# A change to a kernel

A Trainium2 kernel in Tile for eight cores. Each change is traced through the code before it is run; then its result is given, and at the end why.

## The inputs

From the reference program:

~~~python
D_MODEL = 2048
BATCH = 1
SEQ = 512
DEPTH = 1
DEC_BATCH = 1
DEC_SEQ = 256
PAST_LEN = 128
MIX_WIDTH = D_MODEL
F_WIDTH = MIX_WIDTH // 2
F_GROUPS = 8
F_CH = F_WIDTH // F_GROUPS
A_WIDTH = MIX_WIDTH - F_WIDTH
HEAD_DIM = 64
N_Q_HEADS = A_WIDTH // HEAD_DIM
N_KV_HEADS = 4
GQA_GROUP = N_Q_HEADS // N_KV_HEADS
KV_WIDTH = N_KV_HEADS * HEAD_DIM
IN_WIDTH = F_WIDTH + A_WIDTH + 2 * KV_WIDTH
WINDOW = 128
BLOCK = 128
ROPE_THETA = 10000.0
D_FF = 4 * D_MODEL
EPS = 1e-6
NEG_INF = -1e30
kernel_name = "hymba_fnet_swa_encoder"
_drawn_inputs = setup_float32
def setup_float32(seed: int = 0) -> dict:
    key = jax.random.key(0)
    ks = jax.random.split(key, 16)
    f32 = jnp.float32
    nrm = lambda k, shape, s: jax.random.normal(k, shape, f32) * s
    return {
        'x_prompt': nrm(ks[0], (BATCH, SEQ, D_MODEL), 1.0),
        'x_sample': nrm(ks[1], (DEC_BATCH, DEC_SEQ, D_MODEL), 1.0),
        'ln_mix_g': 1.0 + nrm(ks[2], (DEPTH, D_MODEL), 0.02),
        'w_in': nrm(ks[3], (DEPTH, D_MODEL, IN_WIDTH), D_MODEL ** -0.5),
        'w_fourier': nrm(ks[4], (DEPTH, F_GROUPS, F_CH, F_CH), F_CH ** -0.5),
        'attn_sink': nrm(ks[5], (DEPTH, N_Q_HEADS), 0.5),
        'out_norm_fourier_g': 1.0 + nrm(ks[6], (DEPTH, F_WIDTH), 0.02),
        'out_norm_attn_g': 1.0 + nrm(ks[7], (DEPTH, A_WIDTH), 0.02),
        'w_out': nrm(ks[8], (DEPTH, MIX_WIDTH, D_MODEL), MIX_WIDTH ** -0.5),
        'ln_mlp_g': 1.0 + nrm(ks[9], (DEPTH, D_MODEL), 0.02),
        'w_up': nrm(ks[10], (DEPTH, D_MODEL, D_FF), D_MODEL ** -0.5),
        'w_down': nrm(ks[11], (DEPTH, D_FF, D_MODEL), D_FF ** -0.5),
        'ln_final_g': 1.0 + nrm(ks[12], (D_MODEL,), 0.02),
    }
def setup_float32(seed=0):
    import zlib
    import numpy as np
    out = dict(_drawn_inputs(seed))
    spreads = {}
    factors = {'attn_sink': 8.0,
     'out_norm_fourier_g': 5.141,
     'out_norm_attn_g': 5.351,
     'ln_mlp_g': 3.671,
     'ln_final_g': 2.914}
    for name, (base, spread) in spreads.items():
        noise = np.random.default_rng([zlib.crc32(name.encode()), seed]).standard_normal(out[name].shape)
        drawn = base * np.exp(spread * noise) if base else spread * noise
        out[name] = __import__('jax').numpy.asarray(drawn.astype(out[name].dtype))
    for name, factor in factors.items():
        out[name] = (out[name] * factor).astype(out[name].dtype)
    return out
def setup_inputs():
    return {k: jnp.asarray(v).astype(jnp.bfloat16) for k, v in setup_float32(0).items()}
~~~

## The kernel

This version passes the check below. Parts that the changes do not touch are left out, as marked.

~~~python
import contextlib
import ml_dtypes
import numpy as np
import concourse.bass as bass
from concourse import mybir
BF = mybir.dt.bfloat16
F32 = mybir.dt.float32
ALU = mybir.AluOpType
ACT = mybir.ActivationFunctionType
AX = mybir.AxisListType
D = 2048
EPS = 1e-6
ALL8 = ("core_a", "core_b", "hbm")
def input_shard_spec():
    return {
        "w_up": (None, None, ALL8),
        "w_down": (None, ALL8, None),
        "w_out": (None, None, ALL8),
        "w_fourier": (None, ALL8, None, None),
        "attn_sink": (None, ALL8),
        "out_norm_fourier_g": (None, ALL8),
        "out_norm_attn_g": (None, ALL8),
        "ln_mlp_g": (None, ALL8),
    }
def _tables():
    j = np.arange(512)
    ang = 2.0 * np.pi * (np.outer(j, j) % 512) / 512.0
    cs = np.stack([np.cos(ang), np.sin(ang)])
    cs = cs.reshape(2, 4, 128, 512).transpose(2, 0, 1, 3)
    c = np.arange(128)
    ang = 2.0 * np.pi * (np.outer(c, c) % 128) / 128.0
    cc = np.stack([np.cos(ang), np.sin(ang)], axis=1)
    inv = 1.0 / (10000.0 ** (np.arange(0, 64, 2, dtype=np.float32) / 64))
    a = np.arange(512, dtype=np.float32)[None, :] * np.tile(inv, 4)[:, None].astype(np.float32)
    rope = np.stack([np.cos(a), np.sin(a)], axis=1)
    r = np.zeros((64, 64), np.float32)
    for m in range(32):
        r[m + 32, m] = -1.0
        r[m, m + 32] = 1.0
    rot = np.zeros((128, 128), np.float32)
    rot[:64, :64] = r
    rot[64:, 64:] = r
    kdup = np.zeros((128, 128), np.float32)
    kdup[:64, :64] = np.eye(64)
    kdup[:64, 64:] = np.eye(64)
    krot = np.zeros((128, 128), np.float32)
    krot[:64, :64] = r
    krot[:64, 64:] = r
    ident = np.eye(128)
    i, jj = np.arange(128)[:, None], np.arange(128)[None, :]
    mprev = np.where(jj >= i, 0.0, -1e30)
    mnext = np.where(jj <= i, 0.0, -1e30)
    small = np.concatenate([ident, rot, kdup, krot, mprev, mnext, cc.reshape(128, 256)], axis=1)
    blk = (i % 16 == jj % 16).astype(np.float32)
    b = ml_dtypes.bfloat16
    return cs.reshape(128, -1).astype(b), rope.reshape(128, -1).astype(b), small.astype(b), blk
class Plan:
    LAT = {"pe": 0.2, "dve": 0.2, "act": 0.2, "pool": 0.25, "dma": 1.9, "net": 1.0, "evt": 0.0}
    def __init__(self, pools):
        self.pools, self.tasks, self.writers, self.readers = pools, [], {}, {}
    def add(self, eng, dur, fn, r=(), w=(), al=None, pri=50):
        engs = eng if isinstance(eng, dict) else {eng: dur}
        i, deps = len(self.tasks), set()
        for key in r:
            deps.update(self.writers.get(key, ())[-1:])
        for key in w:
            deps.update(self.readers.get(key, ()))
            deps.update(self.writers.get(key, ())[-1:])
        for key in r:
            self.readers.setdefault(key, []).append(i)
        for key in w:
            self.writers.setdefault(key, []).append(i)
            if key not in r:
                self.readers[key] = [] if al is None else self.readers.get(key, [])
        self.tasks.append(dict(i=i, engs=engs, fn=fn, deps=deps, al=al, r=list(r), w=list(w), pri=pri))
    def run(self, alloc):
        tasks = self.tasks
# ... lines 78 to 89 left out
        ready = {i for i, n in pend.items() if n == 0}
        res = lambda e: "dma" if e == "net" else e
        while ready:
            cand = []
            for i in ready:
                t = tasks[i]
                base = 0.0
                if t["al"]:
                    pool, keys = t["al"][0], t["al"][1:]
                    h = hist[pool] + list(keys)
                    us = [u for n in range(len(h) - len(keys), len(h)) if n >= self.pools[pool] for u in users[h[n - self.pools[pool]]]]
                    if any(u not in done for u in us):
                        continue
                    base = max([done[u] + 0.2 for u in us] + [0.0])
                best = None
                for e, d in t["engs"].items():
                    st = max(base, free.get(res(e), 0.0)) if e != "evt" else 0.0
                    for dep in t["deps"]:
                        de = unit[dep]
# ... lines 109 to 133 left out
def kernel(tc, ins, outs):
    nc = tc.nc
    G = [list(range(8))]
# ... lines 137 to 142 left out
    SEQ = {
        "S": dict(x=ins["x_sample"], N=256, nt=2, out=outs[1], dft=1.0 / np.sqrt(256.0 * 128.0)),
        "P": dict(x=ins["x_prompt"], N=512, nt=4, out=outs[0], dft=1.0 / 256.0),
    }
    with contextlib.ExitStack() as es:
        cp = es.enter_context(tc.sbuf_pool(name="const", bufs=1))
        st = es.enter_context(tc.sbuf_pool(name="stat", bufs=1))
        npool = {"tp": 2, "mm": 2, "sm": 3, "op": 1}
        pp = {n: es.enter_context(tc.psum_pool(name="p" + n, bufs=b)) for n, b in npool.items()}
        PS = {}
        def alloc(pool, key):
            if pool == "tp":
                PS[key] = pp[pool].tile([128, 8, 128], BF, name="ps_" + key, tag="tp")
            else:
                PS[key] = pp[pool].tile([128, 512], F32, name="ps_" + key, tag=pool)
        def ctile(shape, name, dt=BF):
            return cp.tile(shape, dt, name=name)
        def stile(shape, name, dt=F32):
            return st.tile(shape, dt, name=name)
        small = ctile([128, small_np.shape[1]], "small")
        ident, rot, kdup, krot, mprev, mnext = (small[:, i * 128 : (i + 1) * 128] for i in range(6))
        cc = small[:, 768:1024]
        blk = ctile([128, 128], "blk", F32)
        wout = ctile([128, 16, 256], "wout")
        wup = ctile([128, 16, 1024], "wup")
        wdn = ctile([128, 8, D], "wdn")
        part = ctile([128, 3, D], "part")
        gT = ctile([128, 16], "gT", F32)
        g_ownf = ctile([128, 4], "g_own", F32)
        grow = ctile([16, 128], "grow")
        grow2 = ctile([4, 128], "grow2")
        gfin = ctile([128, 256], "gfin")
        sink = ctile([128, 2], "sink")
        sinkf = ctile([128, 2], "sinkf", F32)
        nsink = ctile([128, 2], "nsink", F32)
        ones = ctile([128, 128], "ones")
        mhalf = ctile([128, 8], "mhalf", F32)
        uT = ctile([128, 8, 512], "uT")
        relu = ctile([128, 2, 512], "relu")
        wf = ctile([128, 128], "wf")
        cw = ctile([128, 256], "cw")
        prob = ctile([128, 2, 2, 384], "prob")
        pT = ctile([128, 2, 6, 128], "pT")
        dgm = ctile([128, 8, 128], "dgm")
        Rm = ctile([128, 2, 512], "Rm", F32)
        w1 = ctile([128, 512], "w1", F32)
        w2 = ctile([128, 2, 256], "w2", F32)
        w2f = w2[:].rearrange("p a n -> p (a n)")
        osb = ctile([128, 2, 256], "osb")
        junk2 = ctile([128, 256], "junk2")
        def views(buf, i0, *sizes):
            flat = buf[:].rearrange("p a n -> p (a n)")
            o = i0 * D
            out = []
            for n in sizes:
                out.append(flat[:, o : o + n])
                o += n
            return out
        cs = wdn[:, 0:2, :].rearrange("p a n -> p (a n)").rearrange("p (a c n) -> p a c n", a=2, c=4)
        win = wdn[:, 2:5, :].rearrange("p a n -> p (a n)").rearrange("p (c n) -> p c n", c=16)
        ropet, R1S, R1P = views(wdn, 5, 1024, 256, 512)
        rope = ropet.rearrange("p (a n) -> p a n", a=2)
        z0P, z1P, z2P, z0S, z1S = views(wdn, 6, 512, 512, 512, 256, 256)
        z2S, qS, kS, qP, kP, vS = views(wdn, 7, 256, 256, 256, 512, 512, 128)
        (vP,) = views(wdn, 5, 256) if False else (ctile([128, 256], "vP")[:],)
        abS, abP, ofS, oaS = views(part, 0, 512, 1024, 256, 256)
        ofP, oaP, t1P, t2P = views(part, 1, 512, 512, 512, 512)
        t1S, t2S, sq0P, sq1P, sq0S, sq1S = views(part, 2, 256, 256, 512, 512, 256, 256)
        B = dict(R1S=R1S, R1P=R1P, z0P=z0P, z1P=z1P, z2P=z2P, z0S=z0S, z1S=z1S, z2S=z2S, qS=qS, kS=kS, qP=qP, kP=kP, vS=vS, vP=vP,
                 abS=abS, abP=abP, ofS=ofS, oaS=oaS, ofP=ofP, oaP=oaP, t1P=t1P, t2P=t2P, t1S=t1S, t2S=t2S,
                 sq0P=sq0P, sq1P=sq1P, sq0S=sq0S, sq1S=sq1S)
        for k, q in SEQ.items():
            N, nt = q["N"], q["nt"]
            q["W"] = 2 * N + 2 * nt
            q["xT"] = ctile([128, 16, N], "xT" + k)
            q["mix"] = ctile([128, q["W"]], "mix" + k)
            q["mg"] = ctile([128, 8, q["W"]], "mg" + k)
            q["x1g"] = ctile([128, 2, N], "x1g" + k)
            q["x1"] = ctile([128, 2, N], "x1" + k)
            q["hg"] = ctile([128, 8, 2, N], "hg" + k)
            q["x1n"] = ctile([128, nt, 256], "x1n" + k)
            q["x1f"] = ctile([128, nt, 256], "x1f" + k)
            q["r2"] = stile([128, nt], "r2" + k)
            q["ss"] = stile([128, nt], "ss" + k)
            q["r1"] = stile([128, nt], "r1" + k)
            q["rm"] = stile([128, 2 * nt], "rm" + k)
            fx = q["hg"][:].rearrange("p r c n -> p (r c n)")
            fm = q["mg"][:].rearrange("p r n -> p (r n)")
            fu = wup[:].rearrange("p c n -> p (c n)")
            q["ga"] = [fx[:, i * D : (i + 1) * D] for i in range(nt)]
            q["rs"] = [fm[:, i * D : (i + 1) * D] for i in range(nt)]
            q["xo"] = xo = 0 if k == "S" else 2
            q["xt"] = [fu[:, (i + xo) * D : (i + xo + 1) * D] for i in range(nt)]
        shared = []
        for k, q in SEQ.items():
            shared += [q["mg"][:], q["hg"][:], q["x1f"][:]]
        cc_ctx = es.enter_context(tc.collective(replica_groups=G, shared_outs=shared, sems=19))
        sem_i = [0]
        def bcast(dst, src, **kw):
            sem = cc_ctx.sems[sem_i[0]]
            sem_i[0] += 1
            inc = cc_ctx.remote_dma_broadcast_einops(dst, src, remote_sem=sem, **kw)
            cc_ctx.wait_inc(sem, inc, acquire=[dst])
        nc.vector.memset(ones[:], 1.0)
        nc.vector.memset(mhalf[:], -0.5)
        warm = stile([128, 2], "warm")
        nc.scalar.dma_start(out=small[:, 0:128], in_=small_d[:, 0:128])
        nc.scalar.dma_start(out=grow[:], in_=ins["ln_mix_g"][0, :].rearrange("(c p) -> c p", p=128))
        nc.scalar.activation(warm[:], mhalf[:, 0:2], ACT.Exp)
        nc.gpsimd.dma_start(out=grow2[0:1, :], in_=ins["out_norm_fourier_g"][0:1, :])
        nc.gpsimd.dma_start(out=grow2[1:2, :], in_=ins["out_norm_attn_g"][0:1, :])
        nc.gpsimd.dma_start(out=grow2[2:4, :], in_=ins["ln_mlp_g"][0, :].rearrange("(c p) -> c p", p=128))
        nc.gpsimd.dma_start(out=sink[:], in_=ins["attn_sink"][0:1, :].to_broadcast([128, 2]))
        nc.gpsimd.dma_start(out=wf[:], in_=ins["w_fourier"][0, 0, :, :])
        P = Plan(npool)
        add = P.add
        w_in = ins["w_in"]
        kv = pid // 2
        wsrc = w_in[0, :, :].rearrange("(c p) n -> p c n", p=128)
        SYNC = mybir.DependencyInfo(mybir.DependencyClass.Sync, mybir.DependencyReason.DATA)
        chainl = []
        def spaced(dma):
            chainl.append(dma)
            if len(chainl) > 2:
                tc.add_manual_dep(dma.ins, chainl[-3].ins.name, SYNC, reason="spaced loads")
        def copy(e, dst, src):
            (nc.vector.tensor_copy if e == "dve" else nc.scalar.copy)(dst, src)
        def mulc(e, dst, src, ap):
            if e == "dve":
                nc.vector.tensor_scalar(dst, src, ap, None, ALU.mult)
            else:
                nc.scalar.mul(dst, src, ap)
        def tt(dst, a, b, op=ALU.mult):
            nc.vector.tensor_tensor(dst, a, b, op)
        def load(dur, dst, src, w, pri=0):
            add("dma", dur, lambda e: nc.sync.dma_start(out=dst, in_=src), w=w, pri=pri)
        def load_x(k, t):
            q = SEQ[k]
            load(1.58, q["xt"][t], q["x"][0, t * 128 : (t + 1) * 128, :], [f"wu{t + q['xo']}"])
        def load_win(lo, n, src0, name, dur):
            load(dur, win[:, :, lo : lo + n], wsrc[:, :, bass.ds(src0, n)], [f"{name}{c}" for c in range(4)])
        load_x("S", 0)
        load_x("S", 1)
        load_win(128, 128, pid * 128 + 1024, "w1c", 2.9)
        add("dma", 2.9, lambda e: (nc.sync.dma_start(out=win[:, :, 256:320], in_=wsrc[:, :, bass.ds(kv * 64 + 2048, 64)]),
                                   nc.sync.dma_start(out=win[:, :, 320:384], in_=wsrc[:, :, bass.ds(kv * 64 + 2304, 64)])),
            w=[f"w2c{c}" for c in range(4)], pri=0)
        load(0.7, small[:, 128:], small_d[:, 128:], ["small"])
# ... lines 291 to 297 left out
        load(3.2, wout[:], ins["w_out"][0, :, :].rearrange("(c p) n -> p c n", p=128), ["wout"])
        add("dma", 0.2, lambda e: nc.sync.dma_start(out=blk[:], in_=blk_d[:, :]), w=["blk"], pri=1)
        def rstd(name, dst, dkey, src, skey, n, width, pri):
            t = stile([128, width], "t" + name)
            add("dve", 0.08, lambda e: nc.vector.tensor_scalar(t[:], src, 1.0 / n, EPS, ALU.mult, ALU.add), r=skey, w=["t" + name], pri=pri)
            add("pool", 0.4 + 0.15 * width, lambda e: nc.gpsimd.tensor_tensor(dst, t[:], mhalf[:, 0:width], ALU.pow), r=["t" + name], w=[dkey], pri=pri)
        def trans_x(k, t, pri):
            q = SEQ[k]
            xt, xk = q["xt"][t], f"wu{t + q['xo']}"
            for h in range(2):
                key = f"tp{k}{t}{h}"
                def mm(e, h=h, key=key):
                    for c in range(8):
                        nc.tensor.transpose(PS[key][:, c, :], xt[:, (8 * h + c) * 128 : (8 * h + c + 1) * 128], ident)
                add("pe", 0.55, mm, r=[xk], w=[key], al=("tp", key), pri=pri)
                add({"dve": 0.6, "act": 0.9}, 0, lambda e, h=h, key=key: copy(e, q["xT"][:, 8 * h : 8 * h + 8, t * 128 : (t + 1) * 128], PS[key][:]), r=[key], w=[f"xT{k}{h}{t}"], pri=pri)
            junk = uT[:, 0:4, :].rearrange("p c n -> p (c n)")
            add("act", 1.9, lambda e: nc.scalar.activation(junk, xt, ACT.Square, accum_out=q["ss"][:, t : t + 1]), r=[xk], w=[f"ss{k}{t}"], pri=pri + 1)
        def diag(dst, r, n):
            i_ = ident.rearrange("p (o n) -> p o n", o=1).to_broadcast([128, n, 128])
            r_ = r.rearrange("p (j o) -> p j o", o=1).to_broadcast([128, n, 128])
            tt(dst, i_, r_)
        def stat_x(k, pri):
            q = SEQ[k]
            N, nt = q["N"], q["nt"]
            rstd("r1" + k, q["r1"][:], "r1" + k, q["ss"][:], [f"ss{k}{t}" for t in range(nt)], D, nt, pri)
            add("dve", 0.06 + 0.0011 * N, lambda e: diag(dgm[:, 0:nt, :], q["r1"][:], nt), r=["r1" + k], w=["dgm"], pri=pri)
            key = "r" + k
            add("pe", 0.0005 * N, lambda e: nc.tensor.matmul(PS[key][:, 0:N], lhsT=ones[:], rhs=dgm[:, 0:nt, :], start=True, stop=True), r=["dgm"], w=[key], al=("sm", key), pri=pri)
            add({"dve": 0.06 + 0.00105 * N, "act": 0.08 + 0.0008 * N}, 0, lambda e: copy(e, B["R1" + k], PS[key][:, 0:N]), r=[key], w=["R1" + k], pri=pri)
        def event(t, key):
            add("evt", t, lambda e: None, w=[key])
        def scale_win(m, pri, engs):
            for g in range(4):
                def f(e, g=g):
                    if e == "pool":
                        w = win[:, 4 * g : 4 * g + 4, m * 128 : (m + 1) * 128]
                        gb = gT[:, 4 * g : 4 * g + 4].rearrange("p (c o) -> p c o", o=1).to_broadcast([128, 4, 128])
                        nc.gpsimd.tensor_tensor(w, w, gb, ALU.mult)
                    else:
                        for c in range(4 * g, 4 * g + 4):
                            w = win[:, c, m * 128 : (m + 1) * 128]
                            mulc(e, w, w, gT[:, c : c + 1])
                add(engs, 0, f, r=["gT", f"w{m}c{g}"], w=[f"w{m}c{g}"], pri=pri)
        def channel_dft():
            for a in range(2):
                key = f"cw{a}"
                add("pe", 0.1, lambda e, a=a, key=key: nc.tensor.matmul(PS[key][:, 0:128], lhsT=cc[:, a * 128 : (a + 1) * 128], rhs=wf[:], start=True, stop=True), r=["start2", "small"], w=[key], al=("sm", key), pri=6)
                add("act", 0.16, lambda e, a=a, key=key: nc.scalar.mul(cw[:, a * 128 : (a + 1) * 128], PS[key][:, 0:128], 1.0 if a == 0 else -1.0), r=[key], w=["cw"], pri=6)
        def zproj(k, m, pri):
            q = SEQ[k]
            N, nt = q["N"], q["nt"]
            key = f"z{m}{k}p"
            for g in range(4):
                def f(e, g=g):
                    for c in range(4 * g, 4 * g + 4):
                        nc.tensor.matmul(PS[key][:, 0:N], lhsT=win[:, c, m * 128 : (m + 1) * 128], rhs=q["xT"][:, c, :], start=(c == 0), stop=(c == 15))
                add("pe", 4 * 0.0005 * N, f, r=[f"w{m}c{g}"] + [f"xT{k}{g // 2}{t}" for t in range(nt)], w=[key], al=("mm", key) if g == 0 else None, pri=pri)
            add("dve", 0.06 + 0.00106 * N, lambda e: tt(B[f"z{m}{k}"], PS[key][:, 0:N], B["R1" + k]), r=[key, "R1" + k], w=[f"z{m}{k}"], pri=pri)
        def sumsq(k, src, skey, slot, pri):
            q = SEQ[k]
            N, nt = q["N"], q["nt"]
            sq, key = B[f"sq{slot}{k}"], f"ss{slot}{k}"
            add("dve", 0.06 + 0.00055 * N, lambda e: tt(sq, src, src), r=[skey], w=[f"sq{slot}{k}"], pri=pri)
            def f(e):
                for t in range(nt):
                    nc.tensor.matmul(PS[key][:, t : t + 1], lhsT=sq[:, t * 128 : (t + 1) * 128], rhs=ones[:, 0:1], start=True, stop=True)
            add("pe", 0.03 * nt, f, r=[f"sq{slot}{k}"], w=[key], al=("sm", key), pri=pri)
            add("dve", 0.07, lambda e: nc.vector.tensor_copy(q["mix"][:, 2 * N + slot * nt : 2 * N + (slot + 1) * nt], PS[key][:, 0:nt]), r=[key], w=[f"mix{slot}s{k}"], pri=pri)
        def fourier(k, pri):
            q = SEQ[k]
# ... lines 369 to 371 left out
            for t in range(0, nt, 2):
                key = f"ab{k}{t}"
                def f(e, t=t, key=key):
                    for i in range(2):
                        nc.tensor.matmul(PS[key][:, i * 256 : (i + 1) * 256], lhsT=zf[:, (t + i) * 128 : (t + i + 1) * 128], rhs=cw[:], start=True, stop=True)
                add("pe", 0.25, f, r=["z0" + k, "cw"], w=[key], al=("mm", key), pri=pri)
                add({"act": 0.48, "dve": 0.6}, 0, lambda e, t=t, key=key: copy(e, ab[:, t : t + 2, :].rearrange("p t n -> p (t n)"), PS[key][:]), r=[key], w=[f"ab{k}s{t}"], pri=pri)
# ... lines 379 to 381 left out
                def f(e, t0=t):
                    for t in (t0, t0 + 1):
                        for a in range(2):
                            rhs = cs[:, a, t, 0 : 512 : step] if step > 1 else cs[:, a, t, :]
                            nc.tensor.matmul(PS[key][:, 0:N], lhsT=ab[:, t, a * 128 : (a + 1) * 128], rhs=rhs, start=(t == 0 and a == 0), stop=(a == 1 and t == nt - 1))
# ... lines 387 to 396 left out
            def combine(o, plain, pkey, rkey, big2):
                add("dve", big2, lambda e: tt(t2, plain(), rope[:, 0, 0:N]), r=[pkey, "rope"], w=["t2" + k], pri=pri)
                add("dve", big, lambda e: tt(t1, PS[rkey][:, 0:N], rope[:, 1, 0:N]), r=[rkey, "rope"], w=["t1" + k], pri=pri)
                add("dve", bf, lambda e: tt(B[o + k], t1, t2, ALU.add), r=["t1" + k, "t2" + k], w=[o + k], pri=pri)
# ... lines 401 to 408 left out
            def f(e):
                for t in range(nt):
                    nc.tensor.transpose(PS["pv" + k][:, t, 0:64], zkv[64:128, t * 128 : (t + 1) * 128], ident[64:128, 64:128])
            add("pe", 0.06 * nt, f, r=["z2" + k], w=["pv" + k], al=("tp", "pv" + k), pri=pri)
            add({"act": 0.1 + 0.05 * nt, "dve": 0.1 + 0.05 * nt}, 0, lambda e: copy(e, v, PS["pv" + k][:, 0:nt, 0:64]), r=["pv" + k], w=["v" + k], pri=pri)
        def attention(k, pri):
# ... lines 415 to 417 left out
            for b in range(nt):
# ... lines 419 to 426 left out
                def f(e, i=i, b=b, lo=lo, hi=hi, nk=nk):
                    for h in range(2):
                        key = f"s{i}{h}"
                        hp = slice(64 * h, 64 * h + 64)
                        sc = PS[key]
                        nc.tensor.matmul(sc[:, 0:nk], lhsT=qr[hp, b * 128 : (b + 1) * 128], rhs=kr[hp, lo * 128 : (hi + 1) * 128], start=True, stop=False)
                        if lo < b:
                            nc.tensor.matmul(sc[:, 0:128], lhsT=ident, rhs=mprev, start=False, stop=(hi == b))
                        if hi > b:
                            nc.tensor.matmul(sc[:, nk - 128 : nk], lhsT=ident, rhs=mnext, start=False, stop=True)
# ... lines 437 to 440 left out
                def fn(e, mx=mx, negm=negm, es_=es_):
                    nc.vector.scalar_tensor_tensor(negm[:], mx[:], -0.125, nsink[:], ALU.mult, ALU.min)
                    tt(es_[:], negm[:], sinkf[:], ALU.add)
# ... lines 444 to 448 left out
                def fd(e, den=den, rec=rec, sums=sums, es_=es_):
                    tt(den[:], sums[:], es_[:], ALU.add)
                    nc.vector.reciprocal(rec[:], den[:])
                add("dve", 0.3, fd, r=["es" + i, f"sum{i}0", f"sum{i}1"], w=["rec" + i], pri=pri)
                def fp(e, pr=pr, rec=rec, nk=nk):
                    for h in range(2):
                        nc.vector.tensor_scalar(pr[:, h, 0:nk], pr[:, h, 0:nk], rec[:, h : h + 1], None, ALU.mult)
                add("dve", 0.14 + 0.001 * nk, fp, r=["rec" + i, pk + "0", pk + "1"], w=[pk + "0", pk + "1"], pri=pri)
                key = "pt" + i
                def ft(e, pr=pr, nb=nb, key=key):
                    for h in range(2):
                        for j in range(nb):
                            nc.tensor.transpose(PS[key][:, h * nb + j, :], pr[:, h, j * 128 : (j + 1) * 128], ident)
                add("pe", 0.15 * nb, ft, r=[pk + "0", pk + "1"], w=[key], al=("tp", key), pri=pri)
                add({"act": 0.08 + 0.2 * nb, "dve": 0.06 + 0.14 * nb}, 0, lambda e, pt_sb=pt_sb, nb=nb, key=key: copy(e, pt_sb[:, 0 : 2 * nb, :], PS[key][:, 0 : 2 * nb, :]), r=[key], w=[ptk], pri=pri)
                def fv(e, pt_sb=pt_sb, nb=nb, lo=lo, b=b):
                    for h in range(2):
                        for j in range(nb):
                            nc.tensor.matmul(PS["ops" + k][64 * h : 64 * h + 64, b * 128 : (b + 1) * 128], lhsT=v[:, lo + j, :], rhs=pt_sb[:, h * nb + j, :], start=(j == 0), stop=(j == nb - 1))
                add("pe", 0.14 * nb, fv, r=[ptk, "v" + k], w=["ops" + k], al=("op", "ops" + k) if b == 0 else None, pri=pri)
            oa = B["oa" + k]
            add("act", 0.08 + 0.0008 * N, lambda e: nc.scalar.copy(oa, PS["ops" + k][:, 0:N]), r=["ops" + k], w=["oa" + k], pri=pri)
            sumsq(k, oa, "oa" + k, 1, pri)
            add({"dve": 0.06 + 0.0004 * N, "act": 0.08 + 0.0008 * N}, 0, lambda e: mulc(e, q["mix"][:, N : 2 * N], oa, g_ownf[:, 1:2]), r=["oa" + k, "g_own"], w=["mix1" + k], pri=pri)
        def send_mix(k):
            q = SEQ[k]
            add("net", 0.0115 * q["N"], lambda e: bcast(q["mg"][:], q["mix"][:], repeat="R p n -> S p R n"), r=[f"mix0{k}", f"mix1{k}", f"mix0s{k}", f"mix1s{k}"], w=["mg" + k], pri=0)
        def outproj(k, pri):
            q = SEQ[k]
            N, nt, mg = q["N"], q["nt"], q["mg"]
            ss = stile([128, 2 * nt], "ssm" + k)
            add("dve", 0.14, lambda e: nc.vector.tensor_reduce(ss[:], mg[:, :, 2 * N : 2 * N + 2 * nt].rearrange("p r j -> p j r"), AX.X, ALU.add), r=["mg" + k], w=["ssm" + k], pri=pri)
            rstd("rm" + k, q["rm"][:], "rm" + k, ss[:], ["ssm" + k], 1024, 2 * nt, pri)
            add("dve", 0.06 + 0.0011 * 2 * N, lambda e: diag(dgm[:, 0 : 2 * nt, :], q["rm"][:], 2 * nt), r=["rm" + k], w=["dgm"], pri=pri)
            for a in range(2):
                key = f"R{a}{k}"
                add("pe", 0.0005 * N, lambda e, a=a, key=key: nc.tensor.matmul(PS[key][:, 0:N], lhsT=ones[:], rhs=dgm[:, a * nt : (a + 1) * nt, :], start=True, stop=True), r=["dgm"], w=[key], al=("sm", key), pri=pri)
                add({"act": 0.08 + 0.0008 * N, "dve": 0.06 + 0.00105 * N}, 0, lambda e, a=a, key=key: copy(e, Rm[:, a, 0:N], PS[key][:, 0:N]), r=[key], w=[f"Rm{a}"], pri=pri)
            big = 0.06 + 0.00106 * N
            t = [w1[:, 0:N], w2f[:, 0:N]]
            for c in range(2):
                for a in range(2):
                    key = f"w{c}{a}{k}"
                    for g in range(2):
                        def f(e, a=a, g=g, key=key, c=c):
                            for rr in range(4 * g, 4 * g + 4):
                                nc.tensor.matmul(PS[key][:, 0:N], lhsT=wout[:, a * 8 + rr, c * 128 : (c + 1) * 128], rhs=mg[:, rr, a * N : (a + 1) * N], start=(rr == 0), stop=(rr == 7))
                        add("pe", 4 * 0.0005 * N, f, r=["mg" + k, "wout"], w=[key], al=("mm", key) if g == 0 else None, pri=pri)
                    add("dve", big, lambda e, a=a, key=key: tt(t[a], PS[key][:, 0:N], Rm[:, a, 0:N]), r=[key, f"Rm{a}"], w=[f"wt{a}"], pri=pri)
                    if a == 0:
                        add("dve", big, lambda e, c=c: tt(t[0], t[0], q["xT"][:, bass.ds(pid * 2 + c, 1), :].rearrange("p o n -> p (o n)"), ALU.add), r=["wt0"], w=["wt0"], pri=pri)
                add("dve", big, lambda e, c=c: tt(q["x1"][:, c, :], t[0], t[1], ALU.add), r=["wt0", "wt1"], w=[f"x1{k}{c}"], pri=pri)
                add({"dve": 0.06 + 0.0004 * N}, 0, lambda e, c=c: mulc(e, q["x1g"][:, c, :], q["x1"][:, c, :], g_ownf[:, 2 + c : 3 + c]), r=[f"x1{k}{c}"], w=[f"x1g{k}{c}"], pri=pri)
            add("net", 0.0115 * N, lambda e: bcast(q["hg"][:], q["x1g"][:], repeat="R p c n -> S p R c n"), r=[f"x1g{k}0", f"x1g{k}1"], w=["hg" + k], pri=0)
        def x1nat(k, pri):
            q = SEQ[k]
            nt = q["nt"]
            key = "n" + k
            def f(e):
                for t in range(nt):
                    for c in range(2):
                        nc.tensor.transpose(PS[key][:, 2 * t + c, :], q["x1"][:, c, t * 128 : (t + 1) * 128], ident)
            add("pe", 0.15 * nt, f, r=[f"x1{k}0", f"x1{k}1"], w=[key], al=("tp", key), pri=pri)
            add({"dve": 0.06 + 0.14 * nt, "act": 0.08 + 0.2 * nt}, 0, lambda e: copy(e, q["x1n"][:].rearrange("p t n -> p (t n)"), PS[key][:, 0 : 2 * nt, :].rearrange("p t n -> p (t n)")), r=[key], w=["x1n" + k], pri=pri)
            add("net", 0.2 * nt, lambda e: bcast(q["x1f"][:], q["x1n"][:], rearrange="R (S t) b n -> S (R t) b n", sizes=dict(S=8)), r=["x1n" + k, "hg" + k], w=["x1f" + k], pri=1)
            ss, t_ = stile([128, nt], "ss2" + k), stile([128, nt], "tr2" + k)
            def fs(e):
                for t in range(nt):
                    nc.scalar.activation(junk2[:], q["x1f"][:, t, :], ACT.Square, accum_out=ss[:, t : t + 1])
            add("act", 0.35 * nt, fs, r=["x1f" + k], w=["ss2" + k], pri=pri + 5)
            add("pe", 0.1, lambda e: nc.tensor.matmul(PS["r2" + k][:, 0:nt], lhsT=blk[:], rhs=ss[:], start=True, stop=True), r=["ss2" + k], w=["r2p" + k], al=("sm", "r2" + k), pri=pri)
            def fr(e):
                nc.vector.tensor_scalar(t_[:], PS["r2" + k][:, 0:nt], 1.0 / D, EPS, ALU.mult, ALU.add)
                nc.vector.reciprocal(q["r2"][:], t_[:])
            add("dve", 0.3, fr, r=["r2p" + k, "r2" + k], w=["r2v" + k], pri=pri)
        def up(k, pri):
            q = SEQ[k]
            N = q["N"]
            for m in range(8):
                key = f"u{m}{k}"
                for g in range(4):
                    def f(e, g=g, m=m, key=key):
                        for c in range(4 * g, 4 * g + 4):
                            nc.tensor.matmul(PS[key][:, 0:N], lhsT=wup[:, c, m * 128 : (m + 1) * 128], rhs=q["hg"][:, c // 2, c % 2, :], start=(c == 0), stop=(c == 15))
                    add("pe", 4 * 0.0005 * N, f, r=["hg" + k, f"wu{2 * g}", f"wu{2 * g + 1}"], w=[key], al=("mm", key) if g == 0 else None, pri=pri)
                a = relu[:, m % 2, 0:N]
                add("act", 0.08 + 0.0008 * N, lambda e, a=a, key=key: nc.scalar.activation(a, PS[key][:, 0:N], ACT.Relu), r=[key], w=[f"relu{m % 2}"], pri=pri - 10)
                add("dve", 0.06 + 0.00055 * N, lambda e, a=a, m=m: tt(uT[:, m, 0:N], a, a), r=[f"relu{m % 2}"], w=[f"uT{m}"], pri=pri - 10)
        pslot = [0]
        def down(k, b, pri, last=False):
            q = SEQ[k]
            ps_ = pslot[0] % 3
            pslot[0] += 1
            pt = part[:, ps_, :]
            rs = q["rs"][b].rearrange("p (r n) -> p r n", r=8)
            def send(c0, c1):
                bcast(rs[16 * c0 : 16 * c1], pt[:, 256 * c0 : 256 * c1], rearrange="R (S t) (c n) -> S (c t) R n", sizes=dict(S=8, c=c1 - c0))
            for cg in range(4):
                key = f"d{k}{b}{cg}"
                def f(e, cg=cg, key=key):
                    for m in range(8):
                        nc.tensor.matmul(PS[key][:], lhsT=uT[:, m, b * 128 : (b + 1) * 128], rhs=wdn[:, m, cg * 512 : (cg + 1) * 512], start=(m == 0), stop=(m == 7))
                add("pe", 2.1, f, r=[f"uT{m}" for m in range(8)] + [f"wdn{m}" for m in range(8)], w=[key], al=("mm", key), pri=pri)
                dst = pt[:, cg * 512 : (cg + 1) * 512]
                for hh in range(2 if last and cg == 3 else 1):
                    if last and cg == 3:
                        sl = slice(256 * hh, 256 * hh + 256)
                        add("dve" if hh else "act", 0.33, lambda e, key=key, dst=dst, sl=sl: copy(e, dst[:, sl], PS[key][:, sl]), r=[key], w=[f"part{ps_}{cg}{hh}"], pri=0)
                    else:
                        add({"act": 0.48, "dve": 0.6}, 0, lambda e, key=key, dst=dst: copy(e, dst, PS[key][:]), r=[key], w=[f"part{ps_}{cg}"], pri=pri - 15)
                if last and cg == 2:
                    add("net", 1.1, lambda e: send(0, 6), r=[f"part{ps_}{c}" for c in range(3)], w=[f"rs{k}{b}0"], pri=0)
            if last:
                add("net", 0.37, lambda e: send(6, 8), r=[f"part{ps_}30", f"part{ps_}31"], w=[f"rs{k}{b}1"], pri=0)
            else:
                add("net", 1.46, lambda e: send(0, 8), r=[f"part{ps_}{c}" for c in range(4)], w=[f"rs{k}{b}0"], pri=0)
        def final(k, b, pri, last=False):
            q = SEQ[k]
            i = f"{k}{b}"
            sl = b % 2
            rs = q["rs"][b].rearrange("p (r n) -> p r n", r=8)
            y = w2[:, sl, :]
            o = osb[:, sl, :]
            ss, r = stile([128, 1], "ssf" + i), stile([128, 1], "rf" + i)
            key = "f" + i
            if last:
                for j, (p0, p1) in enumerate(((0, 96), (96, 128))):
                    def f(e, p0=p0, p1=p1):
                        for s_ in range(8):
                            nc.tensor.matmul(PS[key][p0:p1, 0:256], lhsT=ident[p0:p1, p0:p1], rhs=rs[p0:p1, s_, :], start=(s_ == 0), stop=(s_ == 7))
                    add("pe", 1.0, f, r=[f"rs{i}{j}"], w=[key], al=("sm", key) if j == 0 else None, pri=pri)
                acc = lambda: PS[key][:, 0:256]
            else:
                add("dve", 2.2, lambda e: nc.vector.tensor_reduce(y, rs.rearrange("p r n -> p n r"), AX.X, ALU.add), r=[f"rs{i}0"], w=[f"wt1", f"y{sl}"], pri=pri)
                acc = lambda: y
            add("dve", 0.33, lambda e: nc.vector.scalar_tensor_tensor(y, acc(), q["r2"][:, b : b + 1], q["x1f"][:, b, :], ALU.mult, ALU.add), r=([key] if last else [f"y{sl}"]) + ["r2v" + k], w=[f"y{sl}"], pri=pri)
            add("act", 0.35, lambda e: nc.scalar.activation(junk2[:], y, ACT.Square, accum_out=ss[:]), r=[f"y{sl}"], w=["ssf" + i], pri=pri)
            key2 = "g" + i
            add("pe", 0.1, lambda e: nc.tensor.matmul(PS[key2][:, 0:1], lhsT=blk[:], rhs=ss[:], start=True, stop=True), r=["ssf" + i], w=[key2], al=("sm", key2), pri=pri)
            t = stile([128, 1], "tf" + i)
            add("dve", 0.08, lambda e: nc.vector.tensor_scalar(t[:], PS[key2][:, 0:1], 1.0 / D, EPS, ALU.mult, ALU.add), r=[key2], w=["tf" + i], pri=pri)
            add("pool", 0.55, lambda e: nc.gpsimd.tensor_tensor(r[:], t[:], mhalf[:, 0:1], ALU.pow), r=["tf" + i], w=["rf" + i], pri=pri)
            add("dve", 0.33, lambda e: nc.vector.scalar_tensor_tensor(o, y, r[:], gfin[:], ALU.mult, ALU.mult), r=["rf" + i, f"y{sl}"], w=[f"o{sl}"], pri=pri)
            g = q["ga"][b]
            add("net", 1.46, lambda e: bcast(g, o, repeat="R (c t) n -> S (R t) (c n)", sizes=dict(c=8)), r=[f"o{sl}"], w=["ga" + i], pri=1)
            add("dma", 1.56, lambda e: nc.sync.dma_start(out=q["out"][0, b * 128 : (b + 1) * 128, :], in_=g), r=["ga" + i], w=["out" + i], pri=2)
        def spin(e):
            for _ in range(2):
                nc.tensor.matmul(PS["spin"][:, 0:128], lhsT=ones[:], rhs=ones[:], start=True, stop=True)
        for i in range(24):
            add("pe", 0.2, spin, w=["spin"], al=("op", "spin") if i == 0 else None, pri=99)
        trans_x("S", 0, 0)
        trans_x("S", 1, 0)
        event(5.0, "grow")
        event(9.5, "grow2")
        event(11.0, "start2")
        add("pe", 0.05, lambda e: nc.tensor.transpose(PS["g"][:, 0, 0:16], grow[:], ident[0:16, 0:16]), r=["grow"], w=["g"], al=("tp", "g"), pri=0)
        add("dve", 0.1, lambda e: nc.vector.tensor_copy(gT[:], PS["g"][:, 0, 0:16]), r=["g"], w=["gT"], pri=0)
        add("pe", 0.05, lambda e: nc.tensor.transpose(PS["g2"][:, 0, 0:4], grow2[:], ident[0:4, 0:4]), r=["grow2"], w=["g2"], al=("tp", "g2"), pri=0)
        def fg(e):
            nc.vector.tensor_copy(g_ownf[:], PS["g2"][:, 0, 0:4])
            nc.vector.tensor_copy(sinkf[:], sink[:])
            nc.vector.tensor_scalar(nsink[:], sinkf[:], -1.0, None, ALU.mult)
        add("dve", 0.35, fg, r=["g2", "start2"], w=["g_own"], pri=0)
        flex = {"dve": 0.65, "act": 1.2}
        scale_win(1, 1, flex)
        stat_x("S", 1)
        scale_win(2, 1, {"dve": 0.65, "act": 1.2, "pool": 0.95})
        zproj("S", 1, 2)
        zproj("S", 2, 2)
        channel_dft()
        ropes("S", 3)
        for t in range(4):
            trans_x("P", t, 8)
        scale_win(0, 5, {"dve": 0.65, "act": 1.2, "pool": 0.95})
        attention("S", 4)
        zproj("S", 0, 5)
        fourier("S", 5)
        send_mix("S")
        for i in (6, 7, 0, 1, 2, 3, 4, 5):
            add("dma", 1.58, lambda e, i=i: spaced(nc.sync.dma_start(out=wup[:, 2 * i : 2 * i + 2, :], in_=ins["w_up"][0, i * 256 : (i + 1) * 256, :].rearrange("(c p) n -> p c n", p=128))), w=[f"wu{i}"], pri=5)
        def lg(e):
            for c in range(8):
                sm = ins["ln_final_g"][c * 256 : (c + 1) * 256]
                nc.sync.dma_start(out=gfin[c * 16 : (c + 1) * 16, :], in_=sm.rearrange("(o n) -> o n", o=1).to_broadcast([16, 256]))
        stat_x("P", 8)
        zproj("P", 1, 9)
# ... lines 636 to 641 left out
        send_mix("P")
        add("dma", 0.2, lg, r=["mgS"], w=["gfin"], pri=6)
        wdn_dead = [["cs"], ["cs"], ["w0c0"], ["w0c3"], ["w0c3"], ["R1P"], ["z0P"], ["qP", "kP", "vS", "z2S"]]
        x1nat("S", 12)
        up("S", 20)
        ABUF = [k2 for k2 in ("cs", "w0c0", "w0c1", "w0c2", "w0c3", "w1c0", "w1c1", "w1c2", "w1c3", "w2c0", "w2c1", "w2c2", "w2c3")]
# ... lines 648 to 654 left out
        for ps_, keys in enumerate((["abSs0", "abPs0", "abPs2", "ofS", "oaS"], ["ofP", "oaP", "t1P", "t2P"], ["t1S", "t2S", "sq0P", "sq1P", "sq0S", "sq1S"])):
# ... lines 656 to 664 left out
        E = mybir.EngineType
        es.enter_context(tc.manual_schedule(engines={E.PE, E.Activation, E.DVE}))
        P.run(alloc)
~~~

## The check

Each version is built for the chip and then run in the instruction-level simulator with its race detector on. The run must end, and the outputs must be finite and agree with the reference within bounds. A version can fail by a data race, a semaphore race, a deadlock, NaN or inf, wrong values, a read of memory that it has not written, or a refusal by the build. The simulator fills memory that was never written with NaN and refuses most reads of bytes that still belong to an earlier tile. Tile gives a tile its slot at its first write; tiles of one tag take their slots in the order in which the code first writes them, while other ready work may be reordered; a deadlock over slots is found when the kernel is built.

## Change 1, to the kernel above

~~~diff
--- before.py
+++ after.py
@@ -51,7 +51,7 @@
     mprev = np.where(jj >= i, 0.0, -1e30)
     mnext = np.where(jj <= i, 0.0, -1e30)
     small = np.concatenate([ident, rot, kdup, krot, mprev, mnext, cc.reshape(128, 256)], axis=1)
-    blk = (i % 16 == jj % 16).astype(np.float32)
+    blk = (i % 16 == jj % 16).astype(np.float32) / D
     b = ml_dtypes.bfloat16
     return cs.reshape(128, -1).astype(b), rope.reshape(128, -1).astype(b), small.astype(b), blk
 class Plan:
@@ -179,6 +179,8 @@
         mhalf = ctile([128, 8], "mhalf", F32)
         uT = ctile([128, 8, 512], "uT")
         relu = ctile([128, 2, 512], "relu")
+        onef = ctile([1, 128], "onef", F32)
+        epsf = ctile([1, 1], "epsf", F32)
         wf = ctile([128, 128], "wf")
         cw = ctile([128, 256], "cw")
         prob = ctile([128, 2, 2, 384], "prob")
@@ -224,6 +226,7 @@
             q["x1f"] = ctile([128, nt, 256], "x1f" + k)
             q["r2"] = stile([128, nt], "r2" + k)
             q["ss"] = stile([128, nt], "ss" + k)
+            q["ssh"] = stile([128, 2, nt], "ssh" + k)
             q["r1"] = stile([128, nt], "r1" + k)
             q["rm"] = stile([128, 2 * nt], "rm" + k)
             fx = q["hg"][:].rearrange("p r c n -> p (r c n)")
@@ -236,7 +239,7 @@
         shared = []
         for k, q in SEQ.items():
             shared += [q["mg"][:], q["hg"][:], q["x1f"][:]]
-        cc_ctx = es.enter_context(tc.collective(replica_groups=G, shared_outs=shared, sems=19))
+        cc_ctx = es.enter_context(tc.collective(replica_groups=G, shared_outs=shared, sems=20))
         sem_i = [0]
         def bcast(dst, src, **kw):
             sem = cc_ctx.sems[sem_i[0]]
@@ -245,6 +248,8 @@
             cc_ctx.wait_inc(sem, inc, acquire=[dst])
         nc.vector.memset(ones[:], 1.0)
         nc.vector.memset(mhalf[:], -0.5)
+        nc.vector.memset(onef[:], 1.0)
+        nc.vector.memset(epsf[:], EPS)
         warm = stile([128, 2], "warm")
         nc.scalar.dma_start(out=small[:, 0:128], in_=small_d[:, 0:128])
         nc.scalar.dma_start(out=grow[:], in_=ins["ln_mix_g"][0, :].rearrange("(c p) -> c p", p=128))
@@ -312,7 +317,9 @@
                 add("pe", 0.55, mm, r=[xk], w=[key], al=("tp", key), pri=pri)
                 add({"dve": 0.6, "act": 0.9}, 0, lambda e, h=h, key=key: copy(e, q["xT"][:, 8 * h : 8 * h + 8, t * 128 : (t + 1) * 128], PS[key][:]), r=[key], w=[f"xT{k}{h}{t}"], pri=pri)
             junk = uT[:, 0:4, :].rearrange("p c n -> p (c n)")
-            add("act", 1.9, lambda e: nc.scalar.activation(junk, xt, ACT.Square, accum_out=q["ss"][:, t : t + 1]), r=[xk], w=[f"ss{k}{t}"], pri=pri + 1)
+            for h in range(2):
+                sl = slice(1024 * h, 1024 * h + 1024)
+                add("act", 1.05, lambda e, h=h, sl=sl: nc.scalar.activation(junk[:, sl], xt[:, sl], ACT.Square, accum_out=q["ssh"][:, h, t : t + 1]), r=[xk], w=[f"ssh{k}{t}{h}"], pri=pri + 1)
         def diag(dst, r, n):
             i_ = ident.rearrange("p (o n) -> p o n", o=1).to_broadcast([128, n, 128])
             r_ = r.rearrange("p (j o) -> p j o", o=1).to_broadcast([128, n, 128])
@@ -320,7 +327,8 @@
         def stat_x(k, pri):
             q = SEQ[k]
             N, nt = q["N"], q["nt"]
-            rstd("r1" + k, q["r1"][:], "r1" + k, q["ss"][:], [f"ss{k}{t}" for t in range(nt)], D, nt, pri)
+            add("dve", 0.07, lambda e: tt(q["ss"][:], q["ssh"][:, 0, :], q["ssh"][:, 1, :], ALU.add), r=[f"ssh{k}{t}{h}" for t in range(nt) for h in range(2)], w=["ss" + k], pri=pri)
+            rstd("r1" + k, q["r1"][:], "r1" + k, q["ss"][:], ["ss" + k], D, nt, pri)
             add("dve", 0.06 + 0.0011 * N, lambda e: diag(dgm[:, 0:nt, :], q["r1"][:], nt), r=["r1" + k], w=["dgm"], pri=pri)
             key = "r" + k
             add("pe", 0.0005 * N, lambda e: nc.tensor.matmul(PS[key][:, 0:N], lhsT=ones[:], rhs=dgm[:, 0:nt, :], start=True, stop=True), r=["dgm"], w=[key], al=("sm", key), pri=pri)
@@ -518,7 +526,7 @@
             add("act", 0.35 * nt, fs, r=["x1f" + k], w=["ss2" + k], pri=pri + 5)
             add("pe", 0.1, lambda e: nc.tensor.matmul(PS["r2" + k][:, 0:nt], lhsT=blk[:], rhs=ss[:], start=True, stop=True), r=["ss2" + k], w=["r2p" + k], al=("sm", "r2" + k), pri=pri)
             def fr(e):
-                nc.vector.tensor_scalar(t_[:], PS["r2" + k][:, 0:nt], 1.0 / D, EPS, ALU.mult, ALU.add)
+                nc.vector.tensor_scalar(t_[:], PS["r2" + k][:, 0:nt], EPS, None, ALU.add)
                 nc.vector.reciprocal(q["r2"][:], t_[:])
             add("dve", 0.3, fr, r=["r2p" + k, "r2" + k], w=["r2v" + k], pri=pri)
         def up(k, pri):
@@ -545,10 +553,11 @@
                 bcast(rs[16 * c0 : 16 * c1], pt[:, 256 * c0 : 256 * c1], rearrange="R (S t) (c n) -> S (c t) R n", sizes=dict(S=8, c=c1 - c0))
             for cg in range(4):
                 key = f"d{k}{b}{cg}"
-                def f(e, cg=cg, key=key):
-                    for m in range(8):
-                        nc.tensor.matmul(PS[key][:], lhsT=uT[:, m, b * 128 : (b + 1) * 128], rhs=wdn[:, m, cg * 512 : (cg + 1) * 512], start=(m == 0), stop=(m == 7))
-                add("pe", 2.1, f, r=[f"uT{m}" for m in range(8)] + [f"wdn{m}" for m in range(8)], w=[key], al=("mm", key), pri=pri)
+                for g in range(2):
+                    def f(e, cg=cg, key=key, g=g):
+                        for m in range(4 * g, 4 * g + 4):
+                            nc.tensor.matmul(PS[key][:], lhsT=uT[:, m, b * 128 : (b + 1) * 128], rhs=wdn[:, m, cg * 512 : (cg + 1) * 512], start=(m == 0), stop=(m == 7))
+                    add("pe", 1.05, f, r=[f"uT{m}" for m in range(4 * g, 4 * g + 4)] + [f"wdn{m}" for m in range(4 * g, 4 * g + 4)], w=[key], al=("mm", key) if g == 0 else None, pri=pri)
                 dst = pt[:, cg * 512 : (cg + 1) * 512]
                 for hh in range(2 if last and cg == 3 else 1):
                     if last and cg == 3:
@@ -584,14 +593,18 @@
             add("dve", 0.33, lambda e: nc.vector.scalar_tensor_tensor(y, acc(), q["r2"][:, b : b + 1], q["x1f"][:, b, :], ALU.mult, ALU.add), r=([key] if last else [f"y{sl}"]) + ["r2v" + k], w=[f"y{sl}"], pri=pri)
             add("act", 0.35, lambda e: nc.scalar.activation(junk2[:], y, ACT.Square, accum_out=ss[:]), r=[f"y{sl}"], w=["ssf" + i], pri=pri)
             key2 = "g" + i
-            add("pe", 0.1, lambda e: nc.tensor.matmul(PS[key2][:, 0:1], lhsT=blk[:], rhs=ss[:], start=True, stop=True), r=["ssf" + i], w=[key2], al=("sm", key2), pri=pri)
-            t = stile([128, 1], "tf" + i)
-            add("dve", 0.08, lambda e: nc.vector.tensor_scalar(t[:], PS[key2][:, 0:1], 1.0 / D, EPS, ALU.mult, ALU.add), r=[key2], w=["tf" + i], pri=pri)
-            add("pool", 0.55, lambda e: nc.gpsimd.tensor_tensor(r[:], t[:], mhalf[:, 0:1], ALU.pow), r=["tf" + i], w=["rf" + i], pri=pri)
+            def fm(e):
+                nc.tensor.matmul(PS[key2][:, 0:1], lhsT=onef[:], rhs=epsf[:], start=True, stop=False)
+                nc.tensor.matmul(PS[key2][:, 0:1], lhsT=blk[:], rhs=ss[:], start=False, stop=True)
+            add("pe", 0.15, fm, r=["ssf" + i], w=[key2], al=("sm", key2), pri=pri)
+            add("pool", 0.6, lambda e: nc.gpsimd.tensor_tensor(r[:], PS[key2][:, 0:1], mhalf[:, 0:1], ALU.pow), r=[key2], w=["rf" + i], pri=pri)
             add("dve", 0.33, lambda e: nc.vector.scalar_tensor_tensor(o, y, r[:], gfin[:], ALU.mult, ALU.mult), r=["rf" + i, f"y{sl}"], w=[f"o{sl}"], pri=pri)
             g = q["ga"][b]
-            add("net", 1.46, lambda e: bcast(g, o, repeat="R (c t) n -> S (R t) (c n)", sizes=dict(c=8)), r=[f"o{sl}"], w=["ga" + i], pri=1)
-            add("dma", 1.56, lambda e: nc.sync.dma_start(out=q["out"][0, b * 128 : (b + 1) * 128, :], in_=g), r=["ga" + i], w=["out" + i], pri=2)
+            for h in range(2 if last else 1):
+                n = 4 if last else 8
+                ps_, cs_ = slice(16 * n * h, 16 * n * h + 16 * n), slice(256 * n * h, 256 * n * h + 256 * n)
+                add("net", 0.183 * n, lambda e, ps_=ps_, cs_=cs_, n=n: bcast(g[:, cs_], o[ps_], repeat="R (c t) n -> S (R t) (c n)", sizes=dict(c=n)), r=[f"o{sl}"], w=[f"ga{i}{h}"], pri=1)
+                add("dma", 0.195 * n, lambda e, cs_=cs_: nc.sync.dma_start(out=q["out"][0, b * 128 : (b + 1) * 128, cs_], in_=g[:, cs_]), r=[f"ga{i}{h}"], w=[f"out{i}{h}"], pri=2)
         def spin(e):
             for _ in range(2):
                 nc.tensor.matmul(PS["spin"][:, 0:128], lhsT=ones[:], rhs=ones[:], start=True, stop=True)
~~~

### Trace

1. The diff, hunk by hunk.
 - `_tables`: `blk` is divided by D = 2048.
 - New const tiles `onef` [1,128] F32 and `epsf` [1,1] F32, each with a DVE memset.
 - New stat tile `ssh` [128,2,nt] per sequence.
 - `sems=19` becomes 20.
 - `trans_x`: one 2048-wide Square becomes two of 1024, with keys `ssh{k}{t}{h}`.
 - `stat_x`: a DVE add joins the two halves into `ss`.
 - `fr`: the `1.0 / D` factor goes and only EPS is added.
 - `down`: the eight matmuls per `cg` become two tasks of four.
 - `final`: a K=1 matmul adds EPS in PSUM; the DVE `tensor_scalar` and tile `tf` go; the Pool `pow` now reads `PS[key2]`. For `last`, the broadcast and the store come in halves.

2. `blk` scale. A float32 array divided by the Python integer D stays float32, and 1/2048 is a power of two, so it is exact. Both users of `blk` must drop their own 1/D. `x1nat` gives sum/D in PSUM, and `fr` adds EPS with `tensor_scalar(..., EPS, None, ALU.add)`, a DVE read of one PSUM tensor. `final` also has no 1/D left. Both agree.

3. Space. The printed const tiles can be added per partition.
 - The common ones: small 2048, blk 512, wout 8192, wup and wdn 65536, part 12288, the gains and sinks 1124, ones and mhalf 288, uT 8192, relu 2048, wf and cw 768, prob and pT 6144, dgm 2048, Rm 4096, w1 and w2 4096, osb, junk2 and vP 2048. They total 119428.
 - The S set is 30768 and the P set 59536, so the sum is 209732 bytes.
 - The Trainium skill's SBUF page gives about 208 KiB usable, which is 212992.
 - Growth is 512 + 4 for the const tiles and 16 + 32 for `ssh`, less 24 for six `tf` tiles: 540 bytes net, giving 210272.

 About 2720 bytes remain for stat tiles, some of them in attention lines left out, and for padding. The total cannot be completed; this stays open as a small risk.

4. Do the split squares cover the row? For h=0, `sl` is 0:1024 and for h=1 it is 1024:2048. `sl` and `h` are bound as lambda defaults. The accumulators are `ssh[:, 0, t]` and `ssh[:, 1, t]`, four bytes each and disjoint. `stat_x` lists `ssh{k}{t}{h}` for all t and h: 4 keys for S, 8 for P. The new add writes `ss` under the key `"ss" + k`, which `rstd` reads. Every byte of `ss` is written by that add before use. `junk` is still `uT[:, 0:4]`, 2048 elements, and is never read as data. Closed.

5. `down`. At g=0, m runs 0..3 with start at m=0 only. At g=1, m runs 4..7 with stop at m=7. The slot is taken by `al=("mm", key) if g == 0 else None`. The second task has `w=[key]`, so `deps.update(self.writers.get(key, ())[-1:])` puts it after the first. The copy has `r=[key]`, and its dependency is the last writer, the g=1 task. Could another group's start matmul fall between the halves and clear bits? It would use another slot, hence another bank, since a [128,512] F32 tile fills 2 KiB. No partial sum is lost.

6. Semaphore count. `send_mix` takes 2, the `hg` broadcasts 2 and `x1f` 2. `down` runs six blocks, and the last one sends twice: 7. `final` runs six: 6. These make 19, agreeing with the old constant if one block is last. The last `final` now sends twice, so 20 are needed and `sems=20` supplies them. Each call takes its own `sem_i`, so no semaphore is shared between the halves.

7. Halved final broadcast. For `last`, n=4. At h=0, `ps_` = 0:64 and `cs_` = 0:1024; at h=1, 64:128 and 1024:2048. With c=4, 64 partitions give t=16. The destination is (R t) = 8·16 = 128 by (c n) = 4·256 = 1024, matching `g[:, cs_]`. The store reads the same columns under the key `ga{i}{h}`, and the slices are bound as defaults. Other blocks have n=8 and slices 0:128 and 0:2048, as before. Closed.

8. The EPS matmul. lhsT is `onef` [1,128], so K=1 and M=128; rhs is `epsf` [1,1], giving out [128,1] = EPS on every partition. Both start at partition 0 and both are F32, as are `blk` and `ss`. It has start=True; the second has start=False and adds sum/D into the same column. TensorE matmuls complete in program order, by the skill's TensorE page. The memsets write both tiles before the plan is run. The value sum/D + EPS is right.

9. Who reads it now? Before, DVE `tensor_scalar` read `PS[key2][:, 0:1]` and wrote `t` in SBUF, and Pool read `t[:]`. That evacuation is gone. The new line is `nc.gpsimd.tensor_tensor(r[:], PS[key2][:, 0:1], mhalf[:, 0:1], ALU.pow)`. Is `PS[key2]` in PSUM? `alloc` for pool `sm` makes it from `pp[pool].tile([128, 512], F32, ...)`, and `pp` holds `tc.psum_pool` pools. Is the engine flexible? No: the call is `nc.gpsimd`, so no engine choice can move it. The Trainium skill's PSUM page says GpSimd cannot touch PSUM, and that any GpSimd op with a PSUM operand fails the compiler back end's verifier. The operand is therefore illegal.

10. Is that line reached? `final` adds the task unconditionally, for `last` and for every other block. Every other Pool call printed keeps to SBUF: `rstd` reads its own SBUF tile `t`, and `scale_win` works on `win` and `gT`. Nothing exempts the new read, whatever the schedule.

11. Weighing. The arithmetic, the keys, the semaphore count and the split groups all close. The space margin is narrow but leads to the same kind of refusal if it fails. The certain fault is the GpSimd operand in PSUM, present in all six `final` blocks and independent of timing, and met when the kernel is built, before any data moves. The forecast is a refusal by the build.

Verdict before the run: the build refuses it (chance of passing: 3 in 100).

### Result

The version was refused by the build.

~~~text
ValueError: I-1331 (InstTensorTensor): ins[0], tensor 'ps_gS0_1324', is in PSUM, which the Pool engine (nc.gpsimd) cannot read or write, and the compiler refuses it. Issue this instruction on nc.vector or nc.scalar, or give it a tensor in SBUF
~~~

## Trying a fix

Step 9 found this fault. The message's `ps_gS0_1324` is `PS[key2]` for `final("S", 0)`, and its `ins[0]` is the first source of the `nc.gpsimd` `pow`. Copying the column to SBUF on DVE keeps the EPS matmul, and no other printed Pool call reads PSUM.

~~~diff
--- before.py
+++ after.py
@@ -598,5 +598,7 @@
                 nc.tensor.matmul(PS[key2][:, 0:1], lhsT=blk[:], rhs=ss[:], start=False, stop=True)
             add("pe", 0.15, fm, r=["ssf" + i], w=[key2], al=("sm", key2), pri=pri)
-            add("pool", 0.6, lambda e: nc.gpsimd.tensor_tensor(r[:], PS[key2][:, 0:1], mhalf[:, 0:1], ALU.pow), r=[key2], w=["rf" + i], pri=pri)
+            t = stile([128, 1], "tf" + i)
+            add("dve", 0.08, lambda e: nc.vector.tensor_copy(t[:], PS[key2][:, 0:1]), r=[key2], w=["tf" + i], pri=pri)
+            add("pool", 0.55, lambda e: nc.gpsimd.tensor_tensor(r[:], t[:], mhalf[:, 0:1], ALU.pow), r=["tf" + i], w=["rf" + i], pri=pri)
             add("dve", 0.33, lambda e: nc.vector.scalar_tensor_tensor(o, y, r[:], gfin[:], ALU.mult, ALU.mult), r=["rf" + i, f"y{sl}"], w=[f"o{sl}"], pri=pri)
             g = q["ga"][b]
~~~

DVE may read PSUM, and the `tf` key orders its copy before Pool's `pow`, which now has only SBUF operands. The six `tf` tiles return 24 bytes per partition, so the growth over the original is 564 bytes against a narrow, incompletely known margin. The refusal could have hidden a fault in the halved last broadcast, the split `down` groups or the K=1 EPS matmul. Their arithmetic and keys agree, so a pass is likely. Chance of passing: 84 in 100.

The patched version passed the check.

The run confirms that the refusal is gone and that the halved broadcast, `sems=20` and the spare space hold together in the simulator; no hunk was tested alone, and the patched version was not run on a chip. The patch cures the fault. It gives up the shorter chain: a DVE task and `tf` return. The count of six `tf` tiles rests on left-out calls. With that task back, DVE could add EPS itself, without `onef`, `epsf` and their matmul.

## Why change 1 failed

The rule that decides the case is stated by the message and by the Trainium skill's PSUM page: GpSimd can neither read nor write PSUM.

In the earlier passing kernel, DVE `tensor_scalar` read `PS[key2][:, 0:1]` and wrote the `stile` `t`, and Pool read `t[:]`. That evacuation was the protection. Adding EPS inside PSUM made the value right but left it where Pool cannot read it.

On a chip. The build refuses this version, so no program exists and nothing reaches a chip.

The trace in hindsight. Step 9 decided it: the removed DVE read, the PSUM origin of `PS[key2]` and the fixed Pool engine.

Step 3 is false in one sum. "The S set is 30768": it is 8192 + 1032 + 8256 + 1024 + 1024 + 8192 + 1024 + 1024 = 29768. So "the sum is 209732" should be 208732, "giving 210272" should be 209272, and "About 2720 bytes remain" should be 3720. The growth of 540 holds. The patched version needs all the tiles of the failing version and the `tf` tiles besides, so its pass closes the space risk that step 3 left open.

The six blocks and the single last one, in steps 3, 6 and 11, rest partly on left-out calls, though 2 + 2 + 2 + 7 + 6 = 19 matches `sems=19`. The scaled `blk`, the EPS matmul, the halved squares, the split groups, the halved broadcast and `sems=20` of steps 2 and 4 to 8 remain in the patched version, which passed.

To carry over. When a change removes the copy between a matmul and a later instruction, check the engine of that instruction against the pool of its new operand: an `nc.gpsimd` instruction may not take a PSUM tile.
